# A change to a kernel

A Trainium2 kernel in raw Bass. Each change is traced through the code before it is run; then its result is given, and at the end why.

## The inputs

From the reference program:

~~~python
D_MODEL = 1024
BATCH = 1
SEQ = 1024
DEPTH = 2
HEAD_DIM = 64
A_HEADS = D_MODEL // 4 // HEAD_DIM
A_WIDTH = A_HEADS * HEAD_DIM
B_HEADS = D_MODEL // 2 // (2 * HEAD_DIM)
B_QK = B_HEADS * 2 * HEAD_DIM
B_V = B_HEADS * 2 * HEAD_DIM
C_WIDTH = D_MODEL // 4
MIX_WIDTH = A_WIDTH + B_V + C_WIDTH
IN_COLS = 3 * A_WIDTH + 2 * B_QK + B_V + 3 * C_WIDTH
SPLITS = (A_WIDTH, 2 * A_WIDTH, 3 * A_WIDTH,
          3 * A_WIDTH + B_QK, 3 * A_WIDTH + 2 * B_QK, 3 * A_WIDTH + 2 * B_QK + B_V,
          3 * A_WIDTH + 2 * B_QK + B_V + C_WIDTH, 3 * A_WIDTH + 2 * B_QK + B_V + 2 * C_WIDTH)
DILATED_PATTERNS = ((128, 1), (512, 4), (2048, 16))
Q_BLOCK = 128
CONV_WIDTH = 3
D_FF = ((8 * D_MODEL // 3 + 127) // 128) * 128
ROPE_THETA = 500000.0
ROPE_FRACTION = 4
NORM_EPS = 1e-6
SUBLN_EPS = 1e-5
kernel_name = "hybrid_dilated_diffattn_shortconv_block"
_drawn_inputs = setup_inputs
def setup_inputs(seed: int = 0) -> dict:
    key = jax.random.key(seed)
    ks = jax.random.split(key, 16)
    def nrm(k, shape, scale):
        return jax.random.normal(k, shape, jnp.float32) * scale
    return {
        "x": nrm(ks[0], (BATCH, SEQ, D_MODEL), 1.0),
        "positions": jnp.tile(jnp.arange(SEQ, dtype=jnp.int32)[None, :], (BATCH, 1)),
        "norm_mix_g": 1.0 + nrm(ks[1], (DEPTH, D_MODEL), 0.05),
        "w_in": nrm(ks[2], (DEPTH, D_MODEL, IN_COLS), D_MODEL ** -0.5),
        "lambda_q1": nrm(ks[3], (DEPTH, HEAD_DIM), 0.1),
        "lambda_k1": nrm(ks[4], (DEPTH, HEAD_DIM), 0.1),
        "lambda_q2": nrm(ks[5], (DEPTH, HEAD_DIM), 0.1),
        "lambda_k2": nrm(ks[6], (DEPTH, HEAD_DIM), 0.1),
        "subln_g": 1.0 + nrm(ks[7], (DEPTH, 2 * HEAD_DIM), 0.05),
        "conv_mix_w": nrm(ks[8], (DEPTH, CONV_WIDTH, C_WIDTH), CONV_WIDTH ** -0.5),
        "w_out": nrm(ks[9], (DEPTH, MIX_WIDTH, D_MODEL), MIX_WIDTH ** -0.5),
        "norm_ffn_g": 1.0 + nrm(ks[10], (DEPTH, D_MODEL), 0.05),
        "w_up": nrm(ks[11], (DEPTH, D_MODEL, 2 * D_FF), D_MODEL ** -0.5),
        "conv_ffn_w": nrm(ks[12], (DEPTH, CONV_WIDTH, D_FF), CONV_WIDTH ** -0.5),
        "w_down": nrm(ks[13], (DEPTH, D_FF, D_MODEL), D_FF ** -0.5),
        "final_g": 1.0 + nrm(ks[14], (D_MODEL,), 0.05),
    }
def setup_inputs(seed=0):
    import zlib
    import numpy as np
    out = dict(_drawn_inputs(seed))
    spreads = {}
    factors = {}
    for name, (base, spread) in spreads.items():
        noise = np.random.default_rng([zlib.crc32(name.encode()), seed]).standard_normal(out[name].shape)
        drawn = base * np.exp(spread * noise) if base else spread * noise
        out[name] = __import__('jax').numpy.asarray(drawn.astype(out[name].dtype))
    for name, factor in factors.items():
        out[name] = (out[name] * factor).astype(out[name].dtype)
    return out
~~~

## The kernel

This version passes the check below. Parts that the changes do not touch are left out, as marked.

~~~python
import math
from contextlib import ExitStack
import numpy as np
import concourse.bass as bass
import concourse.mybir as mybir
P = 128
D_MODEL = 1024
SEQ = 1024
DEPTH = 2
HEAD_DIM = 64
A_UNITS = D_MODEL // 4 // P
B_UNITS = D_MODEL // 2 // P
C_UNITS = D_MODEL // 4 // P
D_FF = ((8 * D_MODEL // 3 + 127) // 128) * 128
F_TILES = D_FF // P
KT = D_MODEL // P
QB = SEQ // P
HALF = 512
# ... lines 19 to 25 left out
NORM_EPS, SUBLN_EPS = 1e-6, 1e-5
# ... lines 27 to 40 left out
SUMMED_FFN, SUMMED = 5, 7
# ... lines 42 to 50 left out
SUMS = ("S1", "S3", "S2", "S4")
# ... lines 52 to 103 left out
FINAL = ATTENDING - 1
EARLY, OPENED = (0, 1, 2), (3, 4)
LATE = (5, 6, 7)
LATE_ORDER = ((5, 0), (6, 0), (7, 0), (7, 1), (6, 1), (5, 1))
NARROW = "narrow"
OUT_TILES = EARLY + OPENED + (NARROW,) + LATE + (LATE[0],)
OUT_ORDER = OPENED + EARLY + LATE
# ... lines 111 to 134 left out
    for layer in range(DEPTH):
# ... lines 136 to 151 left out
    blocks, products, downs = [], 0, 0
# ... lines 153 to 171 left out
    blocks = []
# ... lines 173 to 188 left out
def build(nc, x_t, positions, stream, vectors, first_g, rope, identity, causal, dilation, out_t):
# ... lines 190 to 193 left out
    summed = nc.dram_tensor("summed", (DEPTH, len(SUMS), F_TILES, P, HALF), f32, kind="Internal").ap()
# ... lines 195 to 198 left out
    with ctx:
        def sbuf(name, shape, dtype=f32):
            return ctx.enter_context(nc.sbuf_tensor(name, shape, dtype))
        def sem(name):
            return ctx.enter_context(nc.semaphore(name))
# ... lines 204 to 217 left out
        (x_hi, x_lo, prob, k_lo, v_cur, v_next, heads, rstd_all, cos_t, sin_t, dilated_mask, causal_mask) = shared(
            ("x_hi", [P, KT, SEQ], f32r), ("x_lo", [P, KT, SEQ], f32r), ("prob", [P, 2, 2, SEQ], f32),
            ("k_lo", [P, 2, SEQ], f32r), ("v_cur", [P, QB, P], f32), ("v_next", [P, SEQ], f32),
            ("heads", [P, QB, P], f32), ("rstd_all", [P, SEQ], f32), ("cos_t", [P, SEQ], f32),
            ("sin_t", [P, SEQ], f32), ("dilated_mask", [P, SEQ], f32), ("causal_mask", [P, SEQ], bf16))
        _, x_second = shared(("below_second", [P, 6, KT // 2, 2, HALF], f32), ("x_second", [P, 2, KT // 2, HALF], f32))
# ... lines 224 to 227 left out
        for name in ("B22", "T3", "T2", "T4", "B11", "B21", "T1"):
# ... lines 229 to 235 stand in the diff
        neg_top = sbuf("neg_top", [P, 2, 2])
        total_share = sbuf("total_share", [P, 2, 2, 2])
        total, share = total_share[:, 0, :, :], total_share[:, 1, :, :]
# ... lines 239 to 244 stand in the diff
            return tensor[:, n // 4, n % 4 // 2, n % 2 * HALF:(n % 2 + 1) * HALF]
# ... lines 246 to 259 left out
        lam, lam_exp = heads[:, 6, 0:2 * DEPTH], heads[:, 7, 0:2 * DEPTH]
        place, angle, turns = (heads[:, n, :] for n in range(2, 5))
        sine, cosine = heads[:, 0, :], heads[:, 1, :]
        squares = ((q_next[:, :], k_next[:, :], v_next[:, :], v_cur[:, :, :].rearrange("p b d -> p (b d)"),
                    padded[:, PAD:], prob[:, 0, 1, :], prob[:, 1, 0, :], prob[:, 1, 1, :]),
                   (q_next[:, :], k_next[:, :], heads[:, :, :].rearrange("p b d -> p (b d)"), rstd_all[:, :],
                    x_squares[:, :], more_x_squares[:, :], padded[:, PAD:]))
# ... lines 267 to 273 stand in the diff
        def bank(b, n=1):
            return ps[:, b:b + n, :].rearrange("p b t -> p (b t)")
        PROJ, SCORE, TURNED, HEAD = 0, 2, 6, 7
        CHAINED, SINGLE = (4, 5, 6, 7), (0, 1, 3, 2)
        UP_ADDED = (5, 6, 6, 7)
# ... lines 279 to 285 stand in the diff
        OPEN_BANKS = {OPENED[0]: (PROJ, PROJ + 1), OPENED[1]: (SCORE, SCORE + 2)}
        def groups(i, dilated):
            return [(j, b, min(4, i + 1 - b)) for b in range(0, i + 1, 4) for j in ((1, 0) if dilated else (0,))]
        def half_added(layer, m, t):
            return (layer + 1) * ADDS - (2 - t) * KT + m + 1
# ... lines 291 to 304 left out
        warm_ready = sem("warm_ready")
        pool_seq = sem("pool_seq")
        vectors_in, gain_in = sem("vectors_in"), sem("gain_in")
        eye_in, masks_in = sem("eye_in"), sem("masks_in")
# ... lines 309 to 312 left out
        lam_ready, lam_summed, lam_exped = sem("lam_ready"), sem("lam_summed"), sem("lam_exped")
        angle_ready, tables_free = sem("angle_ready"), sem("tables_free")
        dve_seq, act_seq = sem("dve_seq"), sem("act_seq")
        x_hi_ready, x_lo_ready = sem("x_hi_ready"), sem("x_lo_ready")
        half_done, evac_done = sem("half_done"), sem("evac_done")
        down_done, add_done = sem("down_done"), sem("add_done")
        block_raw, block_hi, block_ready = sem("block_raw"), sem("block_hi"), sem("block_ready")
        product_done, first_kept, combined = sem("product_done"), sem("first_kept"), sem("combined")
# ... lines 321 to 333 stand in the diff
        score_done, top_done = sem("score_done"), sem("top_done")
# ... lines 335 to 348 left out
        out_ready, out_done = sem("out_ready"), sem("out_done")
# ... lines 350 to 543 left out
        def _(pool):
# ... lines 545 to 681 left out
            def add_squares(rows, parts, m, other):
                combine(rows[m][:, parts], rows[m][:, parts], rows[other][:, parts], ALU.add)
            def sum_ffn(layer):
                rows = squares[1]
                for t in range(2):
                    pool.wait_ge(squares_ready[t], KT * (2 * layer + 1) + SUMMED_FFN)
                add_squares(rows, slice(0, SEQ), 0, 1)
                split()
                for m, other in ((2, 3), (0, 2), (0, 4)):
                    add_squares(rows, slice(0, SEQ), m, other)
                pool.sem_inc(pairs_ready, 1)
            def sum_last(t):
                for m in range(0, SUMMED - 1, 2):
                    pool.wait_ge(squares_ready[t], KT * 2 * DEPTH + m + 2)
# ... lines 696 to 707 stand in the diff
                        .then_inc(out_by_pool, 1)
# ... lines 709 to 717 left out
            def angles():
# ... lines 719 to 721 left out
                pool.tensor_scalar(angle, angle, turn_by[:, 0:1], None, ALU.mult).then_inc(pool_seq, 1)
# ... lines 723 to 806 left out
        def _(pe):
# ... lines 808 to 834 left out
            def project_half(n, t, b, between={}):
                s = ready(n)
                take_bank(b)
                for k in range(KT):
                    if k in between:
                        between[k]()
                    ended = three_pass(bank(b), s, slice(k * P, (k + 1) * P), x_hi[:, k, halves_of_t[t]],
                                       x_lo[:, k, halves_of_t[t]], k == 0, k == KT - 1)
                half_ends(b, ended)
            def out_rows(n, t, b, units, start, stop, between={}):
                s = slot_of(n)
                for u in units:
# ... lines 847 to 849 left out
                    ended = three_pass(bank(b), s, slice(u * P, (u + 1) * P), hi[:, halves_of_t[t]],
# ... lines 851 to 857 left out
            def rows_of_product(n, x, b, fresh=None, between={}, start=True, stop=True):
                hi, lo = x_blocks[x]
                for k in range(KT // 2):
# ... lines 861 to 868 left out
                    ended = block_pass(bank(b), n, k, hi[:, k, :], lo[:, k, :], start and k == 0,
                                       stop and k == KT // 2 - 1)
                return ended
# ... lines 872 to 874 left out
                rows_of_product(n, x, b, fresh).then_inc(product_done, 1)
# ... lines 876 to 882 stand in the diff
                        take_bank(b)
                    elif i == 5:
                        pe.wait_ge(first_out, 4 * layer + 1)
                    ended = rows_of_product(blocks[a], x, b, layer, between.get(i, {}), i in (0, 1, 4, 5), i in (2, 3, 6, 7))
                    if i:
                        ended.then_inc(product_done, 1)
# ... lines 889 to 965 left out
            def last_down(layer):
                blocks = [next_block() for _ in range(4)]
                def part(f, m, t, b):
                    return block_pass(bank(b), blocks[m // (KT // 2) * 2 + f], m % (KT // 2),
                                      mix_hi[f][:, halves_of_t[t]], mix_lo[f][:, halves_of_t[t]], f == 0, f == 1)
                pe.wait_ge(mix_ready, layer + 1)
                pe.wait_ge(add_done, half_added(layer, 0, 0) - 1)
                for f in range(2):
                    if f:
                        pe.wait_ge(last_lo, 2 * layer + 1)
                    for m, b in enumerate(ROW_BANKS):
                        if m % (KT // 2) == 0:
                            pe.wait_ge(block_ready, blocks[m // (KT // 2) * 2 + f] + 1)
                        if f == 0 and b in ADDED_UP:
                            pe.wait_ge(combined, PRODUCTS * ((layer + 1) * F_TILES - 1) + ADDED_UP[b])
                        ended = part(f, m, 0, b)
                        if f:
                            ended.then_inc(down_done, 1)
                last = layer == DEPTH - 1
                pe.wait_ge(last_lo, 2 * (layer + 1))
# ... lines 986 to 993 stand in the diff
                        b = ROW_BANKS[m]
                    if last and m >= len(RING):
                        pe.wait_ge(add_done, half_added(layer, m - len(RING), 1))
                    else:
                        pe.wait_ge(add_done, half_added(layer, ROW_BANKS.index(b), 0))
                    for f in range(2):
                        ended = part(f, m, 1, b)
# ... lines 1001 to 1054 stand in the diff
                def heads_of_x(i, t):
                    s, b = ready(tiles[i]), banks[i] + t
                    take_bank(b)
                    if fed is not None:
                        pe.wait_ge(add_done, half_added(fed, ROW_BANKS.index(b), 1))
                    for k in order:
                        w = slice(k * P, (k + 1) * P)
# ... lines 1062 to 1067 left out
                def rests_of_x(i, t):
                    for k in order:
# ... lines 1070 to 1072 left out
                        ended = pe.matmul(bank(banks[i] + t), w_hi[:, slot_of(tiles[i]), w], x_lo[:, k, halves_of_t[t]],
                                          start=False, stop=k == order[-1])
                    half_ends(banks[i] + t, ended)
# ... lines 1076 to 1080 left out
                if fed is not None:
# ... lines 1082 to 1103 stand in the diff
                    if g:
                        pe.wait_ge(top_done, 2 * (g - 1) + 2 - j)
                    for n in range(0, keys, HALF):
                        wide = min(HALF, keys - n)
                        out = ps[:, SCORE + 2 * j + n // HALF, 0:wide]
                        pe.matmul(out, q_split[:, j, queries], k_twice[:, j, n:n + wide], start=True, stop=False)
                        ended = pe.matmul(out, q_split[:, j, queries], k_lo[:, j, n:n + wide], start=False, stop=True)
                    ended.then_inc(score_done, 1)
            def turn_group(g, i, dilated, layer, u, n):
                j, b0, blocks = groups(i, dilated)[n]
# ... lines 1114 to 1119 left out
                for b in range(blocks):
                    ended = pe.transpose(ps[:, TURNED, b * P:(b + 1) * P], prob[:, g % 2, j, (b0 + b) * P:(b0 + b + 1) * P],
# ... lines 1122 to 1124 left out
            def attend_group(g, i, dilated, layer, u, n):
                j, b0, blocks = groups(i, dilated)[n]
# ... lines 1127 to 1150 left out
            def attention(layer):
# ... lines 1152 to 1162 left out
                for u in range(ATTENDING):
                    dilated = u < A_UNITS
                    for i in range(QB):
# ... lines 1166 to 1240 left out
                        for m in range(len(todo)):
# ... lines 1242 to 1245 left out
                            else:
                                ended = attend_group(g, i, dilated, layer, u, m)
                        if left is None:
                            ended.then_inc(head_done, 1)
            def out_projection(layer):
# ... lines 1251 to 1269 left out
                for n, m in enumerate(EARLY):
                    for t in range(2):
                        b = banks[(2 * n + t) % 4]
# ... lines 1273 to 1280 stand in the diff
                late[LATE[0], 1] = next_tile()
                for i, (m, t) in enumerate(LATE_ORDER):
# ... lines 1283 to 1285 left out
                    half_ends(b, out_rows(late[m, t], t, b, tuple(range(MIX_UNITS)), True, True, between.get((m, t), {})))
            for layer in range(DEPTH):
# ... lines 1288 to 1305 left out
        def _(act):
            seen = Seen()
            turned, block_at = [0], [0]
            def load_table(function):
                act.activation(warm[:, 0:1], warm[:, 1:2], function).then_inc(act_seq, 1)
                act.wait_ge(act_seq, seen(act_seq))
            def head_tile(m, t, by):
                act.activation(x_hi[:, m, halves_of_t[t]], h[:, m, halves_of_t[t]], ACT.Copy, scale=by)\
# ... lines 1314 to 1322 stand in the diff
                        act.wait_ge(x_in[t][m // 2], 16)
                        head_tile(m, t, gain[:, m:m + 1])
                    for m in range(KT):
                        square_tile(squares[0][m][:, halves_of_t[t]], m, t)
            def keep_first_product(layer, f):
# ... lines 1328 to 1331 left out
                act.activation(out, bank(STEADY[0][2]), ACT.Copy).then_inc(first_kept, 1)
# ... lines 1333 to 1337 left out
            def prepare_ffn(layer):
# ... lines 1339 to 1348 left out
                def round_row(x, k):
# ... lines 1350 to 1354 left out
                    act.activation(x_blocks[x][0][:, k, :], raw(x, k), ACT.Copy).then_inc(b_hi_ready, 1)
# ... lines 1356 to 1368 stand in the diff
                round_row("B22", 1)
# ... lines 1370 to 1374 left out
                for x, k in ROUNDED[ROUNDED.index(("B12", 0)):ROUNDED.index(("T2", 0))]:
# ... lines 1376 to 1398 left out
            def prepare_next(layer):
                for t in range(2):
                    for m in range(KT):
                        act.wait_ge(add_done, half_added(layer, m, t))
                        head_tile(m, t, gain_of(layer, V_NEXT_G, m))
                    for m in range(KT):
# ... lines 1405 to 1421 stand in the diff
                act.activation(turned_groups[turned[0] % 2][:, 0:size], ps[:, TURNED, 0:size], ACT.Copy)\
                   .then_inc(turned_out, 1)
                turned[0] += 1
            def keep_v():
                act.wait_ge(v_turned, seen(v_turned))
                flat = v_cur[:, :, :].rearrange("p b d -> p (b d)")
                for t in range(2):
                    act.activation(flat[:, halves_of_t[t]], bank(IDLE[t]), ACT.Copy).then_inc(v_kept, 1)
# ... lines 1430 to 1442 left out
            def keep_first(layer):
                part = halves_of_t[0]
# ... lines 1445 to 1466 left out
            def keep_head(g, i, u):
# ... lines 1468 to 1470 left out
                if dilated:
                    for j in range(2):
                        act.activation(heads[:, i, HEAD_DIM * j:HEAD_DIM * (j + 1)],
                                       ps[:, HEAD, HEAD_DIM * j:HEAD_DIM * (j + 1)], ACT.Copy,
                                       scale=share[:, g % 2, j:j + 1]).then_inc(head_out, 1)
                else:
                    act.activation(heads[:, i, :], ps[:, HEAD, 0:P], ACT.Copy, scale=share[:, g % 2, 0:1])\
                       .then_inc(head_out, 1)
                    act.activation(ps[:, HEAD, P:2 * P], ps[:, HEAD, 0:P], ACT.Square,
                                   scale=share[:, g % 2, 0:1], accum_out=head_sums[:, u // FINAL, i:i + 1]).then_inc(head_out, 1)
            def scale_heads(layer):
                heads = heads_of(PENULTIMATE)
                act.wait_ge(roots_ready, layer + 1)
                for b in range(QB):
                    act.activation(heads[:, b, :], heads[:, b, :], ACT.Copy, scale=rs[:, 2, b:b + 1]).then_inc(act_seq, 1)
                act.wait_ge(act_seq, seen(act_seq, QB))
                act.sem_inc(heads_ready, 1)
            def split_second_channel(layer):
                act.wait_ge(half_done, layer * LAYER_HALVES + PROJECTED)
                act.wait_ge(conv_done, (layer + 1) * C_UNITS)
# ... lines 1491 to 1498 stand in the diff
                    dilated = u < A_UNITS
# ... lines 1500 to 1622 left out
            act.dma_start(gain[:, :], first_g).then_inc(gain_in, 16)
# ... lines 1624 to 1630 stand in the diff
            act.dma_start(causal_mask[:, :], causal).then_inc(masks_in, 16)
            act.dma_start(dilated_mask[:, :], dilation).then_inc(masks_in, 16)
            act.wait_ge(angle_ready, seen(angle_ready))
            for wave, out in ((turns, sine), (place, cosine)):
# ... lines 1635 to 1648 stand in the diff
                    if what == "up":
# ... lines 1650 to 1662 left out
        def _(dve):
            seen = Seen()
            half, downs, sums = [0], [0], [0]
# ... lines 1666 to 1718 left out
            def add_part_b(layer, pair):
                add_rows(CHAINED, (0, 1, False))
                tap(layer, 2 * pair + 2, 2)
                dve.sem_inc(conv_ready, 1)
# ... lines 1723 to 1726 left out
            def rest_of_first():
                dve.wait_ge(hi_ready, seen(hi_ready))
                hi, lo = mixed_halves["B11"]
                dve.tensor_tensor(lo, k_next[:, 0:HALF], hi.bitcast(f32), ALU.subtract).then_inc(b1_rested, 1)
# ... lines 1731 to 1733 left out
            def add_half(t, m, b):
                dve.wait_ge(down_done, downs[0] + 1)
# ... lines 1736 to 1747 stand in the diff
                dve.wait_ge(dve_seq, seen(dve_seq))
                dve.tensor_scalar(y.bitcast(i32), y.bitcast(i32), -1.0, float(0x5F3759DF), ALU.mult, ALU.add)\
                   .then_inc(dve_seq, 1)
                dve.wait_ge(dve_seq, seen(dve_seq))
                for _ in range(3):
                    dve.scalar_tensor_tensor(t, y, -0.5, mean, ALU.mult, ALU.mult).then_inc(dve_seq, 1)
                    dve.wait_ge(dve_seq, seen(dve_seq))
                    dve.tensor_tensor(t, t, y, ALU.mult).then_inc(dve_seq, 1)
                    dve.wait_ge(dve_seq, seen(dve_seq))
                    dve.scalar_tensor_tensor(y, t, 1.5, y, ALU.add, ALU.mult).then_inc(dve_seq, 1)
                    dve.wait_ge(dve_seq, seen(dve_seq))
                return y
            def partial(norm, t, first):
                part, rows = halves_of_t[t], squares[norm % 2]
                if first > 1:
                    dve.wait_ge(pairs_ready, {1: 1, 3: 2}[norm])
                for m in range(first, KT):
                    dve.wait_ge(squares_ready[t], KT * norm + m + 1)
                    other = rows[m][:, part] if m < len(rows) else bank(LAST_SQUARES[t])
                    added = dve.tensor_tensor(rows[0][:, part], other, rows[0][:, part], ALU.add)
                    if m < KT - 1:
# ... lines 1769 to 1790 stand in the diff
                dve.stream_shuffle(shuffled[:, part], x[:, part], swap).then_inc(dve_seq, 1)
                dve.wait_ge(dve_seq, seen(dve_seq))
                dve.tensor_tensor(shuffled[:, part], shuffled[:, part], sin_t[:, part], ALU.mult).then_inc(dve_seq, 1)
                dve.wait_ge(dve_seq, seen(dve_seq))
                if between is not None:
                    between()
                dve.tensor_tensor(x[:, part], x[:, part], cos_t[:, part], ALU.mult).then_inc(dve_seq, 1)
                dve.wait_ge(dve_seq, seen(dve_seq))
                dve.tensor_tensor(x[:, part], x[:, part], shuffled[:, part], ALU.add).then_inc(done, 1)
# ... lines 1800 to 1910 left out
            def attention(layer):
                attended = layer * ATTENDING
# ... lines 1913 to 1920 stand in the diff
                    dve.wait_ge(tables_in, 16 * 4)
                rotate(q_next, first, first_rotated)
# ... lines 1923 to 1929 stand in the diff
                for t in range(2):
                    evacuate(t, v_next[:, :], THIRD[t])
# ... lines 1932 to 1999 left out
            def first_blocks(layer):
                norm, rows = 2 * layer + 1, range(KT // 2)
                def take(x, k):
# ... lines 2003 to 2005 left out
                    dve.scalar_tensor_tensor(raw(x, k), h[:, m, halves_of_t[t]], gain_of(layer, V_FFN_G, m),
                                             bank(NORM[t]), ALU.mult, ALU.mult).then_inc(xn_ready, 1)
# ... lines 2008 to 2016 left out
                       .then_inc(b_lo_ready, 1)
# ... lines 2018 to 2029 stand in the diff
                    rest("B11", k)
                add_late(4)
                for k in rows:
# ... lines 2033 to 2045 stand in the diff
                        take(x, k)
                        rest(x, k - 1)
                    if after:
                        take(after, 0)
                        rest(x, rows[-1])
                form("T3", 0, "B22", "B12", ALU.subtract)
                rest("B12", rows[-1])
# ... lines 2053 to 2175 left out
            def next_norm(layer):
                dve.wait_ge(add_done, (layer + 1) * ADDS - 2 * KT)
                for t in range(2):
                    for m, b in enumerate(ROW_BANKS):
# ... lines 2180 to 2188 stand in the diff
                    for m in some:
                        dve.scalar_tensor_tensor(h[:, m, halves_of_t[t]], h[:, m, halves_of_t[t]],
                                                 gain_of(DEPTH - 1, V_NEXT_G, m), bank(NORM[t]),
                                                 ALU.mult, ALU.mult).then_inc(out_ready, 1)
                def add_ends(some):
                    for m in some:
                        add_half(1, m, RING[m % len(RING)])
                dve.wait_ge(add_done, DEPTH * ADDS - 2 * KT)
# ... lines 2197 to 2211 stand in the diff
                for layer in range(DEPTH):
                    c = slice(V_NEG_LAM, V_NEG_LAM + 1)
                    dve.tensor_tensor(vec[:, layer, c], lam_exp[:, 2 * layer + 1:2 * layer + 2],
                                      lam_exp[:, 2 * layer:2 * layer + 1], ALU.subtract).then_inc(dve_seq, 1)
# ... lines 2216 to 2219 left out
                    dve.tensor_tensor(vec[:, layer, V_SUBLN_SCALED:V_SUBLN_SCALED + 1],
# ... lines 2221 to 2228 stand in the diff
            dve.memset(sin_t[:, :], 0.0).then_inc(dve_seq, 1)
# ... lines 2230 to 2232 left out
            dve.sem_inc(tables_free, 1)
# ... lines 2234 to 2236 left out
            for layer in range(DEPTH):
                for n in range(2):
                    c = V_LAMBDA + 2 * n
                    dve.tensor_tensor(lam[:, 2 * layer + n:2 * layer + n + 1], vec[:, layer, c:c + 1],
                                      vec[:, layer, c + 1:c + 2], ALU.mult).then_inc(dve_seq, 1)
                    dve.wait_ge(dve_seq, seen(dve_seq))
            dve.sem_inc(lam_ready, 1)
# ... lines 2244 to 2253 stand in the diff
                feed(layer)
                if layer < DEPTH - 1:
# ... lines 2256 to 2269 left out
    for layer in range(DEPTH):
# ... lines 2271 to 2297 left out
    for layer in range(DEPTH):
# ... lines 2299 to 2331 left out
~~~

## The check

Each version is built for the chip and then run in the instruction-level simulator with its race detector on. The run must end, and the outputs must be finite and agree with the reference within bounds. A version can fail by a data race, a semaphore race, a deadlock, NaN or inf, wrong values, a read of memory that it has not written, or a refusal by the build. The simulator fills memory that was never written with NaN and refuses most reads of bytes that still belong to an earlier tile.

## Change 1, to the kernel above

~~~diff
--- before.py
+++ after.py
@@ -229,7 +229,7 @@
             x_blocks[name] = (sbuf(name + "_hi", [P, KT // 2, HALF], f32r), sbuf(name + "_lo", [P, KT // 2, HALF], f32r))
         x_blocks["B12"] = x_blocks["T4"]
         more_stage = sbuf("more_stage", [P, F_SLOTS - W_SLOTS, D_MODEL])
-        eye, ones = sbuf("eye", [P, P]), sbuf("ones", [P, P])
+        eye, means = sbuf("eye", [P, P]), sbuf("means", [P, P])
         padded = sbuf("padded", [P, PAD + SEQ])
         vec = sbuf("vec", [P, DEPTH, NV])
         gain = sbuf("gain", [P, KT])
@@ -239,6 +239,7 @@
         head_sums = sbuf("head_sums", [P, 2, QB])
         factor = sbuf("factor", [P, 2])
         warm = sbuf("warm", [P, 2])
+        norm_eps = sbuf("norm_eps", [P, 1])
         rs = sbuf("rs", [P, 3, QB])
         ps = ctx.enter_context(nc.psum_tensor("ps", [P, 8, HALF], f32))
         def mix_piece(tensor, n):
@@ -267,7 +268,6 @@
         last_rstd = rstd_all
         scaled = [[prob[:, 0, 0, 0:HALF], prob[:, 0, 0, HALF:], cos_t[:, 0:HALF]], [sin_t[:, 0:HALF], sin_t[:, HALF:]]]
         final_heads = v_next[:, :].rearrange("p (b d) -> p b d", d=P)
-        diagonal = squares[0][0]
         turned_groups = (padded[:, PAD:PAD + HALF], padded[:, PAD + HALF:])
         low, high = slice(0, HEAD_DIM), slice(HEAD_DIM, P)
         halves_of_t = (slice(0, HALF), slice(HALF, SEQ))
@@ -279,7 +279,6 @@
         SPARE = SCORE + 2
         IDLE = (SCORE + 1, SCORE + 3)
         ROW_BANKS, RING = (4, 5, 6, 7, 0, 1, 3, 2), (4, 5, 0, 1)
-        UNREAD, LAST_AGAIN = 6, 7
         NORM, THIRD, LAST_SQUARES = (SCORE, SCORE + 1), (TURNED, HEAD), (TURNED, HEAD)
         CHAIN = (4, 5, 6, 7)
         ADDED_UP = {0: 3, 1: 4, 3: 6, 2: 7}
@@ -321,13 +320,11 @@
         xn_ready, b_hi_ready, b_lo_ready = sem("xn_ready"), sem("b_hi_ready"), sem("b_lo_ready")
         t1_made, t1_lo_ready = sem("t1_made"), sem("t1_lo_ready")
         b21_kept, first_out = sem("b21_kept"), sem("first_out")
-        sums_read = sem("sums_read")
-        spread_again = sem("spread_again")
         tables_saved, tables_back = sem("tables_saved"), sem("tables_back")
         squares_ready, pairs_ready = [sem(f"squares_ready{t}") for t in range(2)], sem("pairs_ready")
         partial_ready, sum_done = sem("partial_ready"), sem("sum_done")
         zeros_ready = sem("zeros_ready")
-        diag_ready, spread_done, rstd_ready = sem("diag_ready"), sem("spread_done"), sem("rstd_ready")
+        sqrt_done, roots_done, rstd_ready = sem("sqrt_done"), sem("roots_done"), sem("rstd_ready")
         next_ready, hi_kept, cur_ready = sem("next_ready"), sem("hi_kept"), sem("cur_ready")
         first_rotated, first_hi_kept, first_ready = sem("first_rotated"), sem("first_hi_kept"), sem("first_ready")
         v_turned, v_kept = sem("v_turned"), sem("v_kept")
@@ -696,12 +693,13 @@
                     add_squares(squares[0], halves_of_t[t], m, m + 1)
                     if m and not (t and m == SUMMED - 3):
                         add_squares(squares[0], halves_of_t[t], 0, m)
-                if not t:
-                    pool.wait_ge(squares_ready[t], KT * 2 * DEPTH + SUMMED)
-                    add_squares(squares[0], halves_of_t[t], 0, SUMMED - 1)
+                    if t and m == SUMMED - 5:
+                        pool.sem_inc(pairs_ready, 1)
+                pool.wait_ge(squares_ready[t], KT * 2 * DEPTH + SUMMED)
+                add_squares(squares[0], halves_of_t[t], SUMMED - 3 if t else 0, SUMMED - 1)
                 pool.sem_inc(pairs_ready, 1)
             def last_rows(t):
-                pool.wait_ge(rstd_ready, 2 * DEPTH + t + 1)
+                pool.wait_ge(rstd_ready, t + 1)
                 for n, m in enumerate(ROWS_BY_POOL[t]):
                     pool.wait_ge(scaled_ready, t * len(ROWS_BY_POOL[0]) + n + 1)
                     pool.tensor_tensor(h[:, m, halves_of_t[t]], scaled[t][n], last_rstd[:, halves_of_t[t]], ALU.mult)\
@@ -876,7 +874,7 @@
             def first_products(layer):
                 blocks = {name: next_block() for name in PLAIN_BLOCKS}
                 block_at[0] += PRODUCTS - len(PLAIN_BLOCKS)
-                between = {0: {2: lambda: sum_last_row(layer)}, 2: {0: lambda: spread(1)}}
+                between = {0: {2: lambda: sum_last_row(layer)}}
                 for i, (a, x, b) in enumerate(PLAIN):
                     pe.wait_ge(block_ready, blocks[a] + 1)
                     if i < 2:
@@ -986,8 +984,6 @@
                 for m in range(KT):
                     if last and m == 4:
                         sum_end(0)
-                    if last and m == 7:
-                        spread(0)
                     if last:
                         b = RING[m % len(RING)]
                     else:
@@ -1001,54 +997,29 @@
                     ended.then_inc(down_done, 1)
                 if last:
                     sum_end(1)
-                    for m in range(2):
-                        for f in range(2):
-                            part(f, m, 1, UNREAD)
-                    spread(1)
-                    pe.matmul(bank(LAST_AGAIN), ones[:, :], diagonal[:, HALF:], start=True, stop=True)\
-                      .then_inc(spread_again, 1)
+            def mean(t, row, start, stop):
+                return pe.matmul(bank(NORM[t]), means[:, :], row[:, halves_of_t[t]], start=start, stop=stop)
             def sum_squares(t):
                 pe.wait_ge(partial_ready, seen(partial_ready))
-                for b in range(QB // 2):
-                    block_of_t = slice(t * HALF + b * P, t * HALF + (b + 1) * P)
-                    ended = pe.matmul(ps[:, NORM[t], b:b + 1], squares[0][0][:, block_of_t], ones[:, 0:1],
-                                      start=True, stop=True)
-                ended.then_inc(sum_done, 1)
+                mean(t, squares[0][0], True, True).then_inc(sum_done, 1)
             def sum_end(t):
-                def add(rows, out):
-                    for b in range(QB // 2):
-                        block_of_t = slice(t * HALF + b * P, t * HALF + (b + 1) * P)
-                        for m in rows:
-                            ended = pe.matmul(ps[:, out, b:b + 1], squares[0][m][:, block_of_t], ones[:, 0:1],
-                                              start=m == rows[0], stop=m == rows[-1])
-                    ended.then_inc(sum_done, 1)
                 pe.wait_ge(pairs_ready, DEPTH + t + 1)
+                if not t:
+                    pe.wait_ge(add_done, half_added(DEPTH - 1, KT - 1, 0))
+                mean(t, squares[0][0], True, False)
                 if t:
-                    pe.wait_ge(squares_ready[t], KT * (2 * DEPTH + 1) - 1)
-                    add((0, SUMMED - 3, SUMMED - 1), NORM[t])
+                    pe.wait_ge(pairs_ready, DEPTH + 3)
+                    mean(t, squares[0][SUMMED - 3], False, False)
                 pe.wait_ge(squares_ready[t], KT * (2 * DEPTH + 1))
-                add((SUMMED,) if t else (0, SUMMED), LAST_AGAIN if t else NORM[t])
+                mean(t, squares[0][SUMMED], False, True).then_inc(sum_done, 1)
             def sum_first_rows(layer):
                 pe.wait_ge(partial_ready, seen(partial_ready))
                 pe.wait_ge(squares_ready[1], KT * (2 * layer + 2) - 1)
-                rows = [squares[1][p] for p in (0, OUT_ORDER.index(LATE_ORDER[4][0]))]
-                for b in range(QB // 2):
-                    for row in rows:
-                        ended = pe.matmul(ps[:, NORM[1], b:b + 1], row[:, HALF + b * P:HALF + (b + 1) * P], ones[:, 0:1],
-                                          start=row is rows[0], stop=row is rows[-1])
-                ended.then_inc(sum_done, 1)
+                mean(1, squares[1][0], True, False)
+                mean(1, squares[1][OUT_ORDER.index(LATE_ORDER[4][0])], False, False)
             def sum_last_row(layer):
                 pe.wait_ge(squares_ready[1], KT * (2 * layer + 2))
-                pe.wait_ge(sums_read, layer + 1)
-                row = squares[1][OUT_ORDER.index(LATE_ORDER[5][0])]
-                for b in range(QB // 2):
-                    ended = pe.matmul(ps[:, NORM[1], b:b + 1], row[:, HALF + b * P:HALF + (b + 1) * P], ones[:, 0:1],
-                                      start=True, stop=True)
-                ended.then_inc(sum_done, 1)
-            def spread(t):
-                pe.wait_ge(diag_ready, seen(diag_ready))
-                pe.matmul(bank(NORM[t]), ones[:, :], diagonal[:, halves_of_t[t]], start=True, stop=True)\
-                  .then_inc(spread_done, 1)
+                mean(1, squares[1][OUT_ORDER.index(LATE_ORDER[5][0])], False, True).then_inc(sum_done, 1)
             def start_normed(order, fed=None):
                 tiles = (next_tile(), next_tile())
                 banks = (PROJ, SPARE)
@@ -1082,22 +1053,17 @@
                     sum_squares(0)
                 else:
                     pe.wait_ge(lam_ready, seen(lam_ready))
-                    pe.matmul(ps[:, HEAD, 0:2 * DEPTH], ones[:, :], lam[:, :], start=True, stop=True)\
+                    pe.matmul(ps[:, HEAD, 0:2 * DEPTH], means[:, :], lam[:, :], start=True, stop=True)\
                       .then_inc(lam_summed, 1)
                 rests_of_x(0, 1)
                 heads_of_x(1, 1)
-                if fed is not None:
-                    spread(0)
-                else:
+                if fed is None:
                     sum_squares(0)
                 rests_of_x(1, 1)
                 n = next_tile()
-                if fed is not None:
-                    project_half(n, 0, THIRD[0], {6: lambda: sum_squares(1)})
-                else:
-                    project_half(n, 0, THIRD[0], {2: lambda: sum_squares(1), 5: lambda: spread(0)})
+                project_half(n, 0, THIRD[0], {6 if fed is not None else 2: lambda: sum_squares(1)})
                 pe.wait_ge(lam_exped, 1)
-                project_half(n, 1, THIRD[1], {4 if fed is not None else 6: lambda: spread(1)})
+                project_half(n, 1, THIRD[1])
             def scores(g, i):
                 keys, queries = (i + 1) * P, slice(i * P, (i + 1) * P)
                 for j in (1, 0):
@@ -1273,8 +1239,7 @@
                         take_bank(b)
                         half_ends(b, three_pass(bank(b), s, slice(m * P, (m + 1) * P), x_hi[:, FINAL, halves_of_t[t]],
                                                 x_lo[:, FINAL, halves_of_t[t]], True, True))
-                between = {(7, 1): {4: lambda: sum_squares(0)}, (6, 1): {2: lambda: spread(0)},
-                           (5, 1): {5: lambda: sum_first_rows(layer)}}
+                between = {(7, 1): {4: lambda: sum_squares(0)}, (5, 1): {5: lambda: sum_first_rows(layer)}}
                 late = {}
                 for m in LATE:
                     late[m, 0] = late[m, 1] = next_tile()
@@ -1314,9 +1279,9 @@
                    .then_inc(x_hi_ready, 1)
             def square_tile(out, m, t):
                 act.activation(out, h[:, m, halves_of_t[t]], ACT.Square).then_inc(squares_ready[t], 1)
-            def keep_rstd(norm, t):
-                act.wait_ge(spread_done, 2 * norm + t + 1)
-                act.activation(rstd_all[:, halves_of_t[t]], bank(NORM[t]), ACT.Copy).then_inc(rstd_ready, 1)
+            def root_of_mean(t, out):
+                act.wait_ge(sum_done, seen(sum_done))
+                act.activation(out, bank(NORM[t]), ACT.Sqrt, bias=norm_eps[:, 0:1]).then_inc(sqrt_done, 1)
             def prepare_loaded():
                 for t in range(2):
                     for m in range(KT):
@@ -1356,13 +1321,18 @@
                 def round_rows(x):
                     for k in range(KT // 2):
                         round_row(x, k)
+                load_table(ACT.Sqrt)
                 for n in range(4):
+                    if n == 3:
+                        root_of_mean(0, bank(NORM[0]))
                     square_late(n)
                 round_rows("B11")
                 square_late(4)
                 round_rows("B21")
                 square_late(5)
                 for k in range(KT // 2):
+                    if k == 2:
+                        root_of_mean(1, bank(NORM[1]))
                     act.wait_ge(b_lo_ready, rested(layer, "B21", k))
                     act.activation(kept_b21[:, k, :], raw("B21", k), ACT.Copy).then_inc(b21_kept, 1)
                 round_row("B22", 0)
@@ -1405,17 +1375,22 @@
                         square_tile(squares[0][m][:, halves_of_t[t]], m, t)
             def prepare_last():
                 layer = DEPTH - 1
-                for t in range(2):
-                    for m in range(KT):
-                        act.wait_ge(add_done, half_added(layer, m, t))
-                        square_tile(squares[0][m][:, halves_of_t[t]], m, t)
-                        if t and m == KT - 2:
-                            keep_rstd(2 * DEPTH, 0)
+                def scale_rows(t):
                     for n, m in enumerate(ROWS_BY_POOL[t]):
                         act.activation(scaled[t][n], h[:, m, halves_of_t[t]], ACT.Copy,
                                        scale=gain_of(layer, V_NEXT_G, m)).then_inc(scaled_ready, 1)
-                act.wait_ge(spread_again, 1)
-                act.activation(last_rstd[:, HALF:], bank(LAST_AGAIN), ACT.Copy).then_inc(rstd_ready, 1)
+                for t in range(2):
+                    for m in range(KT):
+                        if t and m == KT - 1:
+                            scale_rows(1)
+                        act.wait_ge(add_done, half_added(layer, m, t))
+                        square_tile(squares[0][m][:, halves_of_t[t]], m, t)
+                        if t and m == KT // 2 - 1:
+                            root_of_mean(0, bank(NORM[0]))
+                    if not t:
+                        scale_rows(0)
+                        load_table(ACT.Sqrt)
+                root_of_mean(1, bank(NORM[1]))
             def keep_turned(g, i, dilated, n):
                 size = groups(i, dilated)[n][2] * P
                 act.wait_ge(turned_done, turned[0] + 1)
@@ -1491,8 +1466,6 @@
                 act.activation(x_hi[:, C1, :], h[:, C1, :], ACT.Copy).then_inc(mix_hi_done, 1)
             def attention(layer):
                 attended = layer * ATTENDING
-                if layer:
-                    load_table(ACT.Exp)
                 keep_first(layer)
                 exps(step_of(layer, 0, 0), 0)
                 for u in range(ATTENDING):
@@ -1624,7 +1597,7 @@
             act.dma_start(place.bitcast(i32), positions).then_inc(pos_in, 16)
             act.dma_start(turn_by[:, :], rope).then_inc(pos_in, 16)
             act.dma_start(eye[:, :], identity).then_inc(eye_in, 16)
-            act.wait_ge(warm_ready, 1)
+            act.wait_ge(warm_ready, 2)
             load_table(ACT.Copy)
             act.wait_ge(gain_in, 16)
             prepare_loaded()
@@ -1635,14 +1608,16 @@
                 act.activation(out, wave, ACT.Sin).then_inc(act_seq, 1)
                 act.wait_ge(act_seq, seen(act_seq))
             act.wait_ge(lam_summed, seen(lam_summed))
-            act.activation(lam_exp[:, :], ps[:, HEAD, 0:2 * DEPTH], ACT.Exp).then_inc(lam_exped, 1)
+            act.activation(lam_exp[:, :], ps[:, HEAD, 0:2 * DEPTH], ACT.Exp, scale=float(D_MODEL)).then_inc(lam_exped, 1)
             act.wait_ge(tables_free, 1)
             for head in (0, HEAD_DIM):
                 for table, source in ((sin_t, sine), (cos_t, cosine)):
                     act.dma_start(table[head:head + ROPE_DIMS, :], source).then_inc(tables_in, 16)
             for layer in range(DEPTH):
-                keep_rstd(2 * layer, 0)
-                keep_rstd(2 * layer, 1)
+                load_table(ACT.Sqrt)
+                for t in range(2):
+                    root_of_mean(t, rstd_all[:, halves_of_t[t]])
+                load_table(ACT.Exp)
                 attention(layer)
                 prepare_ffn(layer)
                 for what, n in feed_forward():
@@ -1736,12 +1711,9 @@
                 dve.tensor_tensor(h[:, m, halves_of_t[t]], bank(b), h[:, m, halves_of_t[t]], ALU.add)\
                    .then_inc(add_done, 1)
                 downs[0] += 1
-            def rsqrt(sums, width, eps, room, others=None):
+            def rsqrt(sums, width, eps, room):
                 mean, t, y = room
-                if others is None:
-                    dve.tensor_scalar(mean, sums, 1.0 / width, eps, ALU.mult, ALU.add).then_inc(dve_seq, 1)
-                else:
-                    dve.scalar_tensor_tensor(mean, sums, 1.0 / width, others, ALU.mult, ALU.add).then_inc(dve_seq, 1)
+                dve.tensor_scalar(mean, sums, 1.0 / width, eps, ALU.mult, ALU.add).then_inc(dve_seq, 1)
                 dve.wait_ge(dve_seq, seen(dve_seq))
                 dve.tensor_scalar(y.bitcast(i32), mean.bitcast(i32), 1, None, ALU.arith_shift_right)\
                    .then_inc(dve_seq, 1)
@@ -1769,22 +1741,15 @@
                         added.then_inc(dve_seq, 1)
                         dve.wait_ge(dve_seq, seen(dve_seq))
                 added.then_inc(partial_ready, 1)
-            def first_sums():
-                n = QB // 2
-                dve.wait_ge(sum_done, seen(sum_done))
-                dve.tensor_scalar(rs[:, 2, 0:n], ps[:, NORM[1], 0:n], 1.0 / D_MODEL, NORM_EPS, ALU.mult, ALU.add)\
-                   .then_inc(sums_read, 1)
-                dve.wait_ge(sums_read, seen(sums_read))
-                return rs[:, 2, 0:n]
-            def roots(t, others=None, summed=None):
-                dve.wait_ge(sum_done, seen(sum_done))
-                n = QB // 2
-                room = (rs[:, 0, 0:n], rs[:, 1, 0:n], ps[:, NORM[t], P:P + n])
-                y = rsqrt(ps[:, NORM[t] if summed is None else summed, 0:n], D_MODEL, NORM_EPS, room, others)
-                blocks = [P, QB // 2, P]
-                dve.tensor_tensor(diagonal[:, halves_of_t[t]].rearrange("p (b q) -> p b q", q=P),
-                                  eye[:, :].unsqueeze(1).broadcast_to(blocks), y.unsqueeze(2).broadcast_to(blocks),
-                                  ALU.mult).then_inc(diag_ready, 1)
+            def roots_kept(t):
+                dve.wait_ge(sqrt_done, seen(sqrt_done))
+                part = rstd_all[:, halves_of_t[t]]
+                dve.reciprocal(part, part).then_inc(roots_done, 1)
+            def roots_in_bank(t, last=False):
+                dve.wait_ge(sqrt_done, seen(sqrt_done))
+                if last:
+                    dve.reciprocal(last_rstd[:, halves_of_t[t]], bank(NORM[t])).then_inc(rstd_ready, 1)
+                dve.reciprocal(bank(NORM[t]), bank(NORM[t])).then_inc(roots_done, 1)
             def rotate(x, part=slice(0, SEQ), done=next_ready, between=None):
                 swap = [p ^ (ROPE_DIMS // 2) for p in range(32)]
                 dve.wait_ge(evac_done, half[0])
@@ -1913,8 +1878,8 @@
                 first, second = halves_of_t
                 evacuate(0, q_next[:, :], PROJ)
                 evacuate(0, k_next[:, :], SPARE)
+                roots_kept(1)
                 if layer:
-                    roots(1)
                     dve.wait_ge(h_saved[5], 16 * layer)
                     dve.wait_ge(tables_back, 32 * layer)
                 else:
@@ -1923,7 +1888,7 @@
                 dve.wait_ge(first_rotated, 2 * layer + 1)
                 rotate(k_next, first, first_rotated)
                 keep_k(attended, first, 2 * layer + 2)
-                dve.wait_ge(rstd_ready, seen(rstd_ready))
+                dve.wait_ge(roots_done, 4 * layer + 2)
                 evacuate(1, q_next[:, :], PROJ + 1)
                 evacuate(1, k_next[:, :], SPARE + 1)
                 keep_rests(attended, first, 4 * layer + 2, first_ready)
@@ -2018,12 +1983,12 @@
                 def add_late(n):
                     add_out(layer, *LATE_ORDER[n], PROJ + n % 2)
                 partial(norm, 0, SUMMED_FFN)
-                roots(0)
+                roots_in_bank(0)
                 add_late(3)
                 dve.wait_ge(squares_ready[1], KT * norm + SUMMED_FFN + 1)
                 dve.tensor_tensor(squares[1][0][:, HALF:], bank(LAST_SQUARES[1]), squares[1][0][:, HALF:], ALU.add)\
                    .then_inc(partial_ready, 1)
-                dve.wait_ge(spread_done, 2 * norm + 1)
+                dve.wait_ge(roots_done, 2 * norm + 1)
                 for k in rows:
                     take("B11", k)
                 for k in rows:
@@ -2033,13 +1998,12 @@
                     take("B21", k)
                 rest("B21", 0)
                 rest("B21", 1)
-                others = first_sums()
                 add_late(5)
                 rest("B21", 2)
                 rest("B21", 3)
-                roots(1, others)
+                roots_in_bank(1)
                 dve.wait_ge(b_lo_ready, rested(layer, "B21", rows[-1]))
-                dve.wait_ge(spread_done, 2 * norm + 2)
+                dve.wait_ge(roots_done, 2 * norm + 2)
                 take("B22", 0)
                 for x, after in (("B22", "B12"), ("B12", None)):
                     for k in rows[1:]:
@@ -2180,9 +2144,9 @@
                         add_half(t, m, b)
                     absorb(t, range(KT), lambda m: gain_of(layer, V_NEXT_G, m))
                 partial(2 * layer + 2, 0, 1)
-                roots(0)
+                roots_kept(0)
                 partial(2 * layer + 2, 1, 1)
-                dve.wait_ge(rstd_ready, seen(rstd_ready))
+                dve.wait_ge(roots_done, 4 * (layer + 1) + 1)
             def last_norm():
                 rows = [[m for m in range(KT) if m not in ROWS_BY_POOL[t]] for t in range(2)]
                 def out(t, some):
@@ -2197,15 +2161,18 @@
                 for m, b in enumerate(ROW_BANKS):
                     add_half(0, m, b)
                 add_ends((0, 1, 2, 3))
-                roots(0)
-                add_ends((4, 5, 6))
-                dve.wait_ge(rstd_ready, 2 * DEPTH + 1)
+                roots_in_bank(0, True)
+                add_ends((4,))
+                dve.wait_ge(roots_done, 4 * DEPTH + 1)
                 out(0, rows[0][:1])
+                add_ends((5,))
+                out(0, rows[0][1:2])
+                add_ends((6,))
+                out(0, rows[0][2:4])
                 add_ends((7,))
-                out(0, rows[0][1:3])
-                roots(1, first_sums(), LAST_AGAIN)
-                out(0, rows[0][3:])
-                dve.wait_ge(spread_done, 2 * 2 * DEPTH + 2)
+                out(0, rows[0][4:])
+                roots_in_bank(1, True)
+                dve.wait_ge(roots_done, 4 * DEPTH + 2)
                 out(1, rows[1])
             def lambdas():
                 dve.wait_ge(lam_exped, seen(lam_exped))
@@ -2221,8 +2188,9 @@
                                       vec[:, layer, V_SUBLN:V_SUBLN + 1],
                                       vec[:, layer, V_ONE_LESS:V_ONE_LESS + 1], ALU.mult).then_inc(dve_seq, 1)
                     dve.wait_ge(dve_seq, seen(dve_seq))
+            dve.memset(norm_eps[:, :], NORM_EPS).then_inc(warm_ready, 1)
             dve.memset(warm[:, :], 1.0).then_inc(warm_ready, 1)
-            dve.memset(ones[:, :], 1.0).then_inc(dve_seq, 1)
+            dve.memset(means[:, :], 1.0 / D_MODEL).then_inc(dve_seq, 1)
             dve.wait_ge(dve_seq, seen(dve_seq))
             dve.memset(padded[:, 0:PAD], 0.0).then_inc(dve_seq, 1)
             dve.wait_ge(dve_seq, seen(dve_seq))
@@ -2244,10 +2212,8 @@
             partial(0, 0, 1)
             absorb(1, range(KT), g_of)
             partial(0, 1, 1)
-            dve.wait_ge(eye_in, 16)
-            roots(0)
-            roots(1)
-            dve.wait_ge(rstd_ready, seen(rstd_ready))
+            roots_kept(0)
+            dve.wait_ge(roots_done, 1)
             for layer in range(DEPTH):
                 attention(layer)
                 out_projection(layer)
~~~

### Trace

1. The hunks in order:
- `ones` becomes `means`.
- `norm_eps` [P,1] is added (4 bytes per partition).
- `diagonal` goes, and so do `UNREAD` and `LAST_AGAIN`.
- Semaphores: `sums_read`, `spread_again`, `diag_ready`, `spread_done` out; `sqrt_done`, `roots_done` in.
- Pool `sum_last`: one extra `pairs_ready`. `last_rows` waits `rstd_ready` t+1.
- PE: `mean` writes all 512 columns of `bank(NORM[t])` (banks 2, 3). `spread` goes from `first_products`, `last_down`, `start_normed` and `out_projection`. The lam matmul uses `means`.
- Act: `root_of_mean` (Sqrt) in `prepare_ffn`, `prepare_last` and the layer loop. Exp gets scale 1024, and the `warm_ready` wait becomes 2.
- DVE: `roots_kept` and `roots_in_bank` use reciprocal. `first_sums` goes, `last_norm` is reordered, two memsets change, and the `eye_in` wait is removed.

2. Constants. `dve.memset(norm_eps...)` and `dve.memset(warm...)` each increment `warm_ready`, and Act waits 2, so both are written before its first use. `means` is written and followed by a `dve_seq` wait. PE reads it after `partial_ready` or `lam_ready`, both raised later by DVE. The matmul with 1/1024 sums 128 partitions of the eight-row sum, giving the mean over 1024. For lam, the sum is divided by 1024 and Exp multiplies by 1024, both exact powers of two. Closed.

3. Operand legality. Sqrt reads PSUM fp32 with an SBUF [P,1] bias and writes SBUF or PSUM fp32. Reciprocal has one PSUM input and a 4-byte output. Each mean writes 512 fp32, one bank. The Trainium skill's PSUM page allows all of these.

4. `sum_done` / `sqrt_done` / `roots_done`. Per layer, PE raises `sum_done` for norm t=0, norm t=1, FFN t=0 and FFN t=1, then twice at the end: 10. Act's `root_of_mean` calls run in that order: loop (2), `prepare_ffn` (2), per layer, then `prepare_last` (2): 10. DVE `roots_done`: start 1; attention 0 gives 2 (waits 4·0+2=2); FFN norm=1 gives 3 and 4 (waits 2·1+1=3, 4); `next_norm(0)` gives 5 (waits 4·1+1=5); attention 1 gives 6 (waits 6); FFN norm=3 gives 7 and 8 (waits 7, 8); last gives 9 and 10 (waits 9, 10). All match.

5. `rstd_ready` is now raised only by `roots_in_bank(t, True)`: 1, then 2. Pool waits t+1. It sits on the reciprocal that writes `last_rstd`, so the producer carries it. Closed.

6. `pairs_ready`. Two `sum_ffn` calls give 2. `sum_last(0)`: rows 0+1, 2+3 into 0, 4+5 into 0, then row 6 into 0; value 3. `sum_last(1)`: m=0 adds 1 into 0; m=2 adds 3 into 2 and 2 into 0, and `m == SUMMED - 5` (2) gives 4; m=4 adds 5 into 4 and skips row 0; then row 6 goes into 4, giving 5. PE `sum_end(0)` waits 3 and takes rows 0 and 7. `sum_end(1)` waits 4 for row 0, 5 for row 4, then takes row 7. Every row is counted once. The increments follow `add_squares` as in `sum_ffn`; the body of `combine` is left out.

7. Does the last norm overwrite an unread bank? Bank 2 is `ROW_BANKS[7]` and bank 3 is `ROW_BANKS[6]`. `sum_end(0)` waits `half_added(DEPTH - 1, KT - 1, 0)`, after both t=0 additions. `RING` = (4,5,0,1) never touches 2 or 3. Closed.

8. Deadlock in the last norm? DVE does eight t=0 adds, ring adds 0..3, then waits for `sqrt_done`. Act calls `root_of_mean(0)` after squaring t=1, m=3, for which the add is done. PE runs `sum_end(0)` before m=4, needing pool's t=0 sums and 40 in `squares_ready[0]` (5 norms × 8), all available. Then adds 4..7 meet PE parts 4..7, whose ring waits are already satisfied. No cycle. The out slices :1, 1:2, 2:4, 4: cover `rows[0]` in the old order.

9. `scale_rows(1)` now runs before Act's wait for m=7, t=1. If `ROWS_BY_POOL[1]` held 7, it would read that h row early. Its definition is left out. `scaled[1]` has two entries, so two rows are taken; nothing printed shows 7 among them. This stays a risk.

10. FFN, t=0. DVE `partial(norm,0,5)` needs late squares 0..2, issued before Act's `n == 3` root. PE runs `sum_squares(0)` inside (7,1), whose bank 1 needs only late add 1. Then Sqrt, reciprocal and `take` follow in a chain of semaphores. No cycle.

11. FFN, t=1. `sum_first_rows` opens bank 3 with `start=True`, adds `squares[1][6]`, and leaves the group open. `OUT_ORDER` is (3,4,0,1,2,5,6,7), so tile 6 is row 6 and tile 5 is row 5. Late outputs use banks 0 and 1. `sum_last_row` adds row 5 in product 0 with `start=False`. Does a start in between clear bank 3's bits? The zero region is the bank being written, and the old code kept bank 3 sums pending over this same stretch with `spread(1)` as late as product 2. Tile 7 reaches row 0 through `bank(LAST_SQUARES[1])`. The sum is complete.

12. Cycle there? Act does `square_late(5)`, then k=0,1 of B21 needing DVE rests 0 and 1, then the root at `k == 2`. DVE issues rests 0..3 and `add_late(5)` before `roots_in_bank(1)`. PE needs `square_late(5)`, done before Act's loop. Closed.

13. Next norm. `roots_kept(0)` blocks DVE before `partial(...,1,1)`. PE reaches `sum_squares(0)` without needing the second partial, since both `absorb` calls have run. Act is past `prepare_next`. Then `roots_kept(1)` waits for `sum_squares(1)` in the third projection, bank 6, behind no new evacuation. Closed.

14. Were removed waits protecting buffers? `squares[0][0]` is `q_next`. `evacuate(0, q_next)` comes after `roots_kept(0)`, which through `sqrt_done` and `sum_done` proves PE has read half 0. `evacuate(1, ...)` follows `roots_done` 4·layer+2, likewise for half 1. Later scores into banks 2 and 3 follow `first_ready`, raised after `roots_kept(1)`, so Act's reads are over. Closed.

15. `roots_in_bank(t, True)` issues two reciprocals without a wait. Both read the bank and only the second writes it. This is write-after-read on one engine, and the Vector page has the next op start after the pipeline empties. The stale case it warns of is read-after-write, absent here. `take` and `out` follow a `roots_done` wait.

16. `dve.wait_ge(eye_in, 16)` is gone. DVE no longer reads `eye` in the printed roots code. PE transposes still use an identity, and formerly `diag_ready` also ordered PE after the load. Whether PE has its own `eye_in` wait lies in left-out lines. Nothing printed shows it missing, so this is a second risk.

17. Weighing. Counts, banks, group flags and the three engine cycles all close. The riskiest new access is the bank 3 mean left open across product 0, closed by `mean(1, squares[1][OUT_ORDER.index(LATE_ORDER[5][0])], False, True)` and the unused bank. Remaining doubt is the unseen `eye_in` wait (a race) and `ROWS_BY_POOL[1]`. The forecast is a pass.

Verdict before the run: it passes the check (chance of passing: 77 in 100).

### Result

The version passed the check.

## Why change 1 passed

A near version failed with a data race:

~~~text
PsumBankConflict: PSUM bank conflict (core 0): Activation READ(ps) and the earlier DVE READ(ps) both use PSUM bank 2, partitions 0-31, and nothing orders them: the earlier instruction is DVE instruction #2478 and engine Activation is only synchronized with DVE instructions through #2474.
[cut]
~~~

From that version to this one:

~~~diff
--- before.py
+++ after.py
@@ -1283,7 +1283,4 @@
                 act.wait_ge(sum_done, seen(sum_done))
                 act.activation(out, bank(NORM[t]), ACT.Sqrt, bias=norm_eps[:, 0:1]).then_inc(sqrt_done, 1)
-            def keep_last_rstd(t):
-                act.wait_ge(roots_done, 4 * DEPTH + t + 1)
-                act.activation(last_rstd[:, halves_of_t[t]], bank(NORM[t]), ACT.Copy).then_inc(rstd_ready, 1)
             def prepare_loaded():
                 for t in range(2):
@@ -1386,5 +1383,4 @@
                     for m in range(KT):
                         if t and m == KT - 1:
-                            keep_last_rstd(0)
                             scale_rows(1)
                         act.wait_ge(add_done, half_added(layer, m, t))
@@ -1396,5 +1392,4 @@
                         load_table(ACT.Sqrt)
                 root_of_mean(1, bank(NORM[1]))
-                keep_last_rstd(1)
             def keep_turned(g, i, dilated, n):
                 size = groups(i, dilated)[n][2] * P
@@ -1751,6 +1746,8 @@
                 part = rstd_all[:, halves_of_t[t]]
                 dve.reciprocal(part, part).then_inc(roots_done, 1)
-            def roots_in_bank(t):
+            def roots_in_bank(t, last=False):
                 dve.wait_ge(sqrt_done, seen(sqrt_done))
+                if last:
+                    dve.reciprocal(last_rstd[:, halves_of_t[t]], bank(NORM[t])).then_inc(rstd_ready, 1)
                 dve.reciprocal(bank(NORM[t]), bank(NORM[t])).then_inc(roots_done, 1)
             def rotate(x, part=slice(0, SEQ), done=next_ready, between=None):
@@ -2165,5 +2162,5 @@
                     add_half(0, m, b)
                 add_ends((0, 1, 2, 3))
-                roots_in_bank(0)
+                roots_in_bank(0, True)
                 add_ends((4,))
                 dve.wait_ge(roots_done, 4 * DEPTH + 1)
@@ -2175,5 +2172,5 @@
                 add_ends((7,))
                 out(0, rows[0][4:])
-                roots_in_bank(1)
+                roots_in_bank(1, True)
                 dve.wait_ge(roots_done, 4 * DEPTH + 2)
                 out(1, rows[1])
~~~

The easiest place to break was the last norm. After the root and its reciprocal, bank 2 holds the factor that DVE's `out(0, ...)` reads five times through `bank(NORM[t])`, while Pool needs an SBUF copy in `last_rstd`.

The near version had Act make that copy. It waited for `roots_done` at 4 * DEPTH + t + 1, which orders Act behind the reciprocal alone. Act's earlier `add_done` wait for row 6 also covers the first two `out` reads, but nothing covers the later ones. The message shows this: Act is synchronized only through DVE #2474, and DVE #2478 also reads bank 2. Likely #2474 is the addition of row 6 and #2478 a later `out` read.

The deciding rule comes from the message and the Trainium skill's PSUM page: two engines must not use one bank and quadrant at once, even when both only read.

Here `dve.reciprocal(last_rstd[:, halves_of_t[t]], bank(NORM[t])).then_inc(rstd_ready, 1)` makes the copy on DVE. Act's last access to bank 2 is the Sqrt, which DVE awaits through `sqrt_done`. Pool reads SBUF behind `rstd_ready`. PE's `sum_end(1)` goes to bank 3. The same line with t=1 serves bank 3.

On a chip. No chip run of this version is shown, and a pass in the simulator leaves that open.

The trace in hindsight. The forecast was right. Steps 4, 5 and 7 carry it: the counts of 10, the `rstd_ready` producer, and PE against bank 2. No step asked whether Act and DVE could read bank 2 together after the root, the near version's fault. Step 15 is false in "the next op start after the pipeline empties": the Vector page adds that an op that is not held starts earlier; its write-after-read worry did not show in the run. Step 17's "unused bank", for the stretch that step 11 traced, rests on `PLAIN`, left out. Steps 9 and 16 also rested on left-out lines; the pass settles both for the simulator: no race from `ROWS_BY_POOL[1]` or the dropped `eye_in` wait. The other recounted numbers hold.

To carry over. When a PSUM value is shared by a copy on one engine and repeated reads on another, check every later read of that bank against the copy, reads against reads included; a wait on the value's producer orders none of them.
